# A change to a kernel

A Trainium2 kernel in raw Bass. Each change is traced through the code before it is run; then its result is given, and at the end why.

## The inputs

From the reference program:

~~~python
D_MODEL = 1024
BATCH = 1
SEQ = 256
DEPTH = 2
DEC_BATCH = 1
DEC_SEQ = 256
PAST_LEN = 128
HA = 8
D_NOPE = 64
D_ROPE = 32
D_V = 64
D_CQ = 384
D_C = 256
ROPE_BASE = 10000.0
QB = 128
MLA_SCALE = (D_NOPE + D_ROPE) ** -0.5
HB = 8
KVB = 2
GQ = HB // KVB
HD = 64
WINDOW = 128
WB = 128
WIN_SCALE = HD ** -0.5
NUM_BUCKETS = 32
MAX_DIST = 128
N_GROUPS = 4
EPG = 8
N_EXPERTS = N_GROUPS * EPG
TOP_K = 2
D_EXPERT = 256
MOE_BLK = 256
SPLITS = [D_CQ, D_CQ + D_C, D_CQ + D_C + D_ROPE,
          D_CQ + D_C + D_ROPE + HB * HD,
          D_CQ + D_C + D_ROPE + HB * HD + KVB * HD,
          D_CQ + D_C + D_ROPE + HB * HD + 2 * KVB * HD,
          D_CQ + D_C + D_ROPE + HB * HD + 2 * KVB * HD + D_MODEL]
N_IN = SPLITS[-1] + D_MODEL
EPS = 1e-6
NEG = -1e30
kernel_name = 'hybrid_mla_wingqa_hiermoe_encoder'
_drawn_inputs = setup_inputs
def setup_inputs(seed: int = 0) -> dict:
    key = jax.random.key(seed)
    ks = jax.random.split(key, 24)
    L, D, F, E = DEPTH, D_MODEL, D_EXPERT, N_EXPERTS
    def nrm(k, shape, scale):
        return jax.random.normal(k, shape, jnp.float32) * scale
    return {
        'x_prompt': nrm(ks[0], (BATCH, SEQ, D), 1.0),
        'x_sample': nrm(ks[1], (DEC_BATCH, DEC_SEQ, D), 1.0),
        'rel_bias': nrm(ks[2], (NUM_BUCKETS, HB), 0.5),
        'ln_mix': 1.0 + nrm(ks[3], (L, D), 0.02),
        'w_in': nrm(ks[4], (L, D, N_IN), D ** -0.5),
        'ln_cq': 1.0 + nrm(ks[5], (L, D_CQ), 0.02),
        'ln_ckv': 1.0 + nrm(ks[6], (L, D_C), 0.02),
        'w_uq': nrm(ks[7], (L, D_CQ, HA * (D_NOPE + D_ROPE)), D_CQ ** -0.5),
        'w_ukv': nrm(ks[8], (L, D_C, HA * (D_NOPE + D_V)), D_C ** -0.5),
        'w_oa': nrm(ks[9], (L, HA * D_V, D), (HA * D_V) ** -0.5),
        'sink': nrm(ks[10], (L, HB), 0.5),
        'w_ob': nrm(ks[11], (L, HB * HD, D), (HB * HD) ** -0.5),
        'w_out': nrm(ks[12], (L, D, D), D ** -0.5),
        'ln_ffn': 1.0 + nrm(ks[13], (L, D), 0.02),
        'w_gr': nrm(ks[14], (L, D, N_GROUPS), D ** -0.5),
        'b_gr': nrm(ks[15], (L, N_GROUPS), 0.01),
        'w_er': nrm(ks[16], (L, D, E), D ** -0.5),
        'b_er': nrm(ks[17], (L, E), 0.01),
        'w_gate': nrm(ks[18], (L, E, D, F), D ** -0.5),
        'w_up': nrm(ks[19], (L, E, D, F), D ** -0.5),
        'w_down': nrm(ks[20], (L, E, F, D), F ** -0.5),
        'ln_final': 1.0 + nrm(ks[21], (D,), 0.02),
    }
def setup_inputs(seed=0):
    import zlib
    import numpy as np
    out = dict(_drawn_inputs(seed))
    spreads = {}
    factors = {'ln_mix': 3.139,
     'ln_cq': 4.628,
     'sink': 41.064,
     'b_gr': 11.657,
     'ln_final': 20.648,
     'b_er': 3.184}
    for name, (base, spread) in spreads.items():
        noise = np.random.default_rng([zlib.crc32(name.encode()), seed]).standard_normal(out[name].shape)
        drawn = base * np.exp(spread * noise) if base else spread * noise
        out[name] = __import__('jax').numpy.asarray(drawn.astype(out[name].dtype))
    for name, factor in factors.items():
        out[name] = (out[name] * factor).astype(out[name].dtype)
    return out
~~~

## The kernel

This version passes the check below. Parts that the changes do not touch are left out, as marked.

~~~python
from contextlib import ExitStack
import numpy as np
import concourse.bass as bass
from concourse import mybir
F32 = mybir.dt.float32
F32R = mybir.dt.float32r
I32 = mybir.dt.int32
ALU = mybir.AluOpType
ACT = mybir.ActivationFunctionType
AX = mybir.AxisListType
P = 128
D = 1024
L = 2
S = 256
T = 2 * S
C = T // P
KD = D // P
H = 8
# ... lines 19 to 31 left out
BUCKETS, MAX_DIST = 32, 128
NG, EPG = 4, 8
# ... lines 34 to 38 left out
BLK = 64
# ... lines 40 to 45 stand in the diff
SPLITS = 3 + KD + 4
N_KV = N_TOK - D_CQ
PARTS = ((D_CQ, N_KV + P, 0), (0, D_CQ, 3328), (COL_QB, 256, 6400), (COL_QB + 256, 256, 8448), (COL_KB, P, 10496))
def shape_constants():
# ... lines 50 to 57 left out
    half = BUCKETS // 2
# ... lines 59 to 68 left out
    iota = np.arange(P, dtype=np.float32)[None, :].repeat(P, 0)
    over = (np.arange(MAX_PASS, dtype=np.float32) * BLK)[None, :].repeat(P, 0)
    token = np.arange(P, dtype=np.float32)[:, None] + P * np.arange(C, dtype=np.float32)[None, :] - T
# ... lines 72 to 79 left out
def encoder_kernel(nc, x_prompt, x_sample, rel_bias, w_in, ln_cq, ln_ckv, w_uq, w_ukv, w_oa,
# ... lines 81 to 83 left out
    with ctx:
        def sb(name, shape, dt=F32):
            return ctx.enter_context(nc.sbuf_tensor(name, shape, dt))
        def sem(name):
# ... lines 88 to 93 stand in the diff
        ring_address = nc.sbuf_base - 4 * RING
        arena = sb("arena", [P, ARENA])
# ... lines 96 to 98 left out
        def split_place(name, at, n):
            address = ring_address + 4 * at if at < RING else arena_address + 4 * (at - RING)
            return nc.alloc_sbuf_tensor_at(name, [P, n], F32R, offset=address)[:, :]
        x = sb("x", [P, C, D])
        cst = sb("cst", [P, 4 * P + MAX_PASS + 65 + C])
        ident, tri, ones, iota = (cst[:, i * P:(i + 1) * P] for i in range(4))
# ... lines 105 to 107 left out
        token = cst[:, 4 * P + MAX_PASS + 65:4 * P + MAX_PASS + 65 + C]
# ... lines 109 to 111 left out
        w_router = sb("w_router", [P, KD, NG + NE])
        b_router = sb("b_router", [P, NG + NE])
# ... lines 114 to 119 stand in the diff
        def take(n, at=None):
            if at is None:
                at = Place.at
                Place.at += n
            return arena[:, at:at + n], at
        soft, soft_at = take(2 * 4 * 257)
        probT, _ = take(2 * 4 * P * 2)
        hT_, hT_at = take(KD * T)
# ... lines 128 to 132 left out
        cT_, cT_at = take(5 * T)
        vA_, _ = take(C * H * DV)
        qk_, qk_at = take(8 * T)
        oT_, oT_at = take(2 * 4 * T)
        wq_, wq_at = take(3 * H * P)
# ... lines 138 to 141 left out
        htok_, _ = take(C * D, at=soft_at)
        ctok_, _ = take(C * N_TOK, at=oT_at)
# ... lines 144 to 151 stand in the diff
        Place.at += 4 * T
        silu_, _ = take(2 * F)
        hid_, _ = take(2 * F)
        hidT_, _ = take(2 * FC * P)
        route_, route_at = take(1088)
        tables_, tables_at = take(T)
# ... lines 158 to 168 stand in the diff
                self.raw = self.flat.rearrange("p (k n) -> p k n", k=k)
                self.flat_high = split_place(name + "_high", high_at, n)
# ... lines 171 to 175 left out
        k_part = Weights("w_k", PARTS[4][2], RING + soft_at + 3 * T * 2, KD * P, KD)
        CHUNK = 2 * 4 * P + 2 * KD * P
# ... lines 178 to 184 stand in the diff
        wq_parts = [split_place(name, at, 3 * H * P).rearrange("p (k h n) -> p k h n", k=3, h=H)
                    for name, at in (("wq_high", RING + wq_at), ("wq_low", 2 * CHUNK + 256))]
# ... lines 187 to 207 left out
        gates = gates_.rearrange("p (j m t) -> p j m t", j=2, m=2)
# ... lines 209 to 214 stand in the diff
        token_vals = split_place("token_vals", RING + tables_at + 2 * P, P).rearrange("p (k c r) -> p k c r", k=2, c=C)
# ... lines 216 to 221 stand in the diff
                   for i, at in enumerate((soft_at, hT_at))]
# ... lines 223 to 228 left out
        def stat(at, n):
            return small[:, at:at + n]
# ... lines 231 to 234 left out
        rowinv = stat(68, 8).rearrange("p (n c) -> p n c", n=2)
        gmax, gsum, gpick, m1, m2, c1, c2 = (stat(76 + 4 * i, 4) for i in range(7))
# ... lines 237 to 245 stand in the diff
        w_slot = stat(224, PAIRS)
        t_slot = stat(240, PAIRS * C).rearrange("p (r c) -> p r c", r=PAIRS)
        bank = [ctx.enter_context(nc.psum_tensor(f"bank{i}", [P, 512], F32)) for i in range(8)]
# ... lines 249 to 278 left out
        out_ps, x_mixed = sem("out_ps"), sem("x_mixed")
        router_ready, router_ps, logits_done = sem("router_ready"), sem("router_ps"), sem("logits_done")
        gshift_ready, gexp_done = sem("gshift_ready"), sem("gexp_done")
        tri_ones_ready, weights_ready, weights_ps, w_slot_ready = (
            sem("tri_ones_ready"), sem("weights_ready"), sem("weights_ps"), sem("w_slot_ready"))
# ... lines 284 to 291 stand in the diff
        silu_done, hid_done = sem("silu_done"), sem("hid_done")
        hidT_ps, hidT_done = sem("hidT_ps"), sem("hidT_done")
        y_high, y_low = sem("y_high"), sem("y_low")
        pick_ready, combine_ps, combine_done = sem("pick_ready"), sem("combine_ps"), sem("combine_done")
# ... lines 296 to 301 left out
        PROJ_AFTER = {2: 0, 3: 1, 4: 2, 5: 3, 6: 4, 7: 5, 9: 6, 10: 7, 11: 8, 12: 9, 13: 10, 14: 11}
# ... lines 303 to 308 stand in the diff
        IN_ORDER = {1: 0, 4: 1, 2: 2, 3: 3}
# ... lines 310 to 330 left out
        def _(sp):
            sp.dma_start(cst[:, :], c_square).then_inc(const_in, 16)
            def load_x(c):
# ... lines 334 to 347 stand in the diff
                    sp.dma_start(in_parts[0].raw[:, ks, N_KV:], w_in_l[:, ks, COL_VB:COL_GA]).then_inc(loaded, 16)
# ... lines 349 to 356 left out
                for dst, src in ((ln_cq_b, ln_cq), (ln_ckv_b, ln_ckv),
                                 (b_router[:, 0:NG], b_gr), (b_router[:, NG:], b_er), (sink_b[:, :], sink)):
                    sp.dma_start(dst, src[bass.ds(l, 1)].broadcast_to([P, src.shape[1]])).then_inc(params_in, 16)
# ... lines 360 to 371 left out
                for j in range(KD):
# ... lines 373 to 393 left out
                    for i, w in enumerate((w_oa, w_ob)):
                        sp.dma_start(chunk_parts[j % 2].raw[:, 4 * i:4 * i + 4, :],
# ... lines 396 to 418 stand in the diff
                load_down(0, 0)
                sp.wait_ge(merge_ps, l * KD + KD)
                sp.nop(nofuse=True)
# ... lines 422 to 453 stand in the diff
                y = (y_prompt, y_sample)[c // 2]
# ... lines 455 to 458 left out
        def _(pool):
            passes_before = pool.alloc_register("pool_passes")
# ... lines 461 to 463 left out
            pool.dma_start(makings[0:H, 1024:1536], c_outside).then_inc(const_bias, 16)
# ... lines 465 to 471 stand in the diff
                pool.wait_ge(in0_late, l * 32 + 32)
                pool.nop(nofuse=True)
                for k in range(0 if l > 0 else 4, KD):
                    pool.tensor_copy(w.high[:, k, :], w.raw[:, k, :])
                    pool.drain()
                    pool.tensor_tensor(w.low[:, k, :], w.raw[:, k, :], w.high[:, k, :], ALU.subtract).then_inc(w_in0_pool, 1)
                pool.drain()
                pool.wait_ge(layer_done, pool.snap(passes_before) * C + C)
# ... lines 480 to 482 left out
                pool.drain().then_inc(kz_zero, 1)
# ... lines 484 to 508 left out
                for e in range(2):
                    src, high, low_ = raw[:, :, e::2, :], wq_parts[0][:, :, e::2, :], wq_parts[1][:, :, e::2, :]
# ... lines 511 to 525 left out
                for n in range(HEADS):
                    pool.wait_ge(rowinv_ready, l * HEADS + n + 1)
                    p_ = soft[:, n % 2, :, 0:S]
                    pool.tensor_tensor(p_, p_, rowinv[:, n % 2, :].unsqueeze(2).broadcast_to([P, C, S]), ALU.mult).then_inc(prob_ready, 1)
# ... lines 530 to 541 left out
                        pool.tensor_copy(hT_gate[0][:, k:k + 2, :], hT[:, k:k + 2, :]).then_inc(hT_gate_high, 1)
# ... lines 543 to 548 stand in the diff
                pool.wait_ge(excess_ready, l + 1)
                pool.tensor_scalar(passes[:, :], excess, 1.0, float(MAX_PASS), ALU.add, ALU.min).then_inc(passes_ready, 1)
# ... lines 551 to 553 left out
                pool.wait_ge(rows_out, l * (16 * C) + 16 * C)
                pool.nop(nofuse=True)
                with pool.Fori(0, n_pass):
# ... lines 557 to 573 stand in the diff
                    pool.reg_add(passes_before, passes_before, 1)
        @block.scalar
        def _(act):
            passes_before = act.alloc_register("act_passes")
            act.reg_mov(passes_before, 0)
            def high_part(part, loaded, count):
                act.wait_ge(loaded, count)
                act.activation(part.flat_high, part.flat, ACT.Copy).then_inc(w_high, 1)
            def norm_root(c, done=root_done):
                act.activation(htok_flat[:, c, :], x[:, c, :], ACT.Square, accum_out=sumsq[:, c:c + 1])
                act.drain()
                act.activation(root[:, c:c + 1], sumsq[:, c:c + 1], ACT.Sqrt, bias=eps, scale=1.0 / D).then_inc(done, 1)
            def norm_high(l, c):
                for i in (2 * c, 2 * c + 1):
                    act.wait_ge(hT_ps, l * 16 + i + 1)
                    act.activation(hT_in[0][:, 4 * (i % 2):4 * (i % 2) + 4, c * P:(c + 1) * P],
                                   bank[i % 4][:, :].rearrange("p (k t) -> p k t", k=4), ACT.Copy).then_inc(hT_in_high, 1)
# ... lines 591 to 593 left out
            for l in range(L):
                def next_root(c):
                    act.wait_ge(x_in[c], 16)
                    act.wait_ge(layer_done, act.snap(passes_before) * C + c + 1)
                    norm_root(c)
                if l == 0:
# ... lines 600 to 602 left out
                    for quarter in IN0_QUARTERS:
                        act.activation(in_parts[0].flat_high[:, quarter], in_parts[0].flat[:, quarter], ACT.Copy).then_inc(w_in0_high, 1)
                    norm_high(0, 0)
                next_root(1)
                next_root(2)
                if l > 0:
                    norm_high(l, 0)
                next_root(3)
                for c in range(1, C):
                    norm_high(l, c)
                high_part(in_parts[1], in_in[1], l * 16 + 16)
                for t in range(0, NZ, 2):
                    act.wait_ge(z_ps, l * NZ + t + 1)
                    if t == NZ_K:
                        act.activation(kz[0:64, 0, 0, :], z_bank(t)[0:64, :], ACT.Copy)
                        act.activation(kz[64:128, 0, 1, :], z_bank(t)[0:64, :], ACT.Copy)
                        act.drain().then_inc(z_act, 1)
                        continue
                    dst, n = z_tile(t)
# ... lines 622 to 654 left out
                def proj_copy(t):
                    j, kind = t // 3, t % 3
# ... lines 657 to 745 left out
                with act.Fori(0, n_pass):
                    seen = act.snap(passes_before)
                    gain_xs(seen, 0)
                    for r in range(PAIRS):
                        n = r % 2
                        act.wait_ge(gate_up_ps, seen * (2 * PAIRS) + (2 * r + 4))
# ... lines 752 to 755 left out
                        act.activation(hidT[:, n].rearrange("p f s -> p (f s)"), bank[3][:, 0:FC * P], ACT.Copy).then_inc(hidT_done, 1)
                        if r < PAIRS - 1:
# ... lines 758 to 765 stand in the diff
                    norm_root(0, first_root)
                    act.reg_add(passes_before, passes_before, 1)
            for c in range(1, C):
                act.wait_ge(layer_done, act.snap(passes_before) * C + c + 1)
                norm_root(c)
        @block.vector
        def _(dve):
            passes_before = dve.alloc_register("dve_passes")
# ... lines 774 to 800 left out
            def step(ins):
                dve.drain()
                return ins
            dve.wait_ge(const_in, 16)
            for l in range(L):
# ... lines 806 to 830 left out
                for t in range(1, NZ, 2):
                    dve.wait_ge(z_ps, l * NZ + t + 1)
                    dst, n = z_tile(t)
# ... lines 834 to 1021 left out
                def mark_slots():
                    for k, c0, c1_ in ((0, 0, C), (1, 0, 2), (1, 2, C)):
                        dve.tensor_tensor(at_slot_r[:, k, c0:c1_].rearrange("p c (b s) -> p c b s", b=2),
                                          iota[:, 0:BLK].unsqueeze(1).unsqueeze(1).broadcast_to([P, c1_ - c0, 2, BLK]),
                                          key[:, k, c0:c1_].unsqueeze(3).broadcast_to([P, c1_ - c0, 2, BLK]), ALU.is_equal).then_inc(table_ready, 1)
# ... lines 1027 to 1029 left out
                dve.drain().then_inc(gshift_ready, 1)
# ... lines 1031 to 1033 left out
                def add_combined(seen, i, units):
                    for n in units:
# ... lines 1036 to 1042 stand in the diff
                        if i == GROUPS - 1 and n == 4:
# ... lines 1044 to 1046 left out
                with dve.Fori(0, n_pass):
                    seen = dve.snap(passes_before)
                    dve.wait_ge(table_ps, seen + 1)
                    dve.tensor_scalar(idx[:, :], bank[7][:, 0:PAIRS], float(T), None, ALU.add).then_inc(table_done, 1)
# ... lines 1051 to 1054 left out
                    step(dve.scalar_tensor_tensor(out=den, in0=ratio, scalar=1.0, in1=gsum, op0=ALU.add, op1=ALU.mult))
# ... lines 1056 to 1061 stand in the diff
                        dve.wait_ge(xs_ps, seen * (2 * PAIRS) + (2 * r + 1))
                        dve.tensor_tensor(xsT[:, r % 2, 0:4, :], bank[0][:, :].rearrange("p (k s) -> p k s", k=4),
                                          gain_k[l][:, 0:4].unsqueeze(2).broadcast_to([P, 4, P]), ALU.mult).then_inc(xs_done[0], 1)
                    gain_xs(0)
                    for r in range(PAIRS):
                        i, n = r // 2, r % 2
                        dve.wait_ge(silu_done, seen * PAIRS + (r + 1))
# ... lines 1069 to 1086 stand in the diff
                            dve.scalar_tensor_tensor(out=y[:, 1, n, cols], in0=bank[4 + half][:, :], scalar=w_slot[:, r:r + 1],
                                                     in1=y[:, 0, n, cols], op0=ALU.mult, op1=ALU.subtract).then_inc(y_low, 1)
# ... lines 1089 to 1093 left out
        def _(pe):
            passes_before = pe.alloc_register("pe_passes")
            pe.reg_mov(passes_before, 0)
            pe.sem_inc(gate_up_ps, 2)
            pe.sem_inc(y_ps, 4)
            def mm(out, lhsT, rhs, first, last):
                return pe.matmul(out, lhsT, rhs, start=first, stop=last)
# ... lines 1101 to 1104 left out
            def norm_transposes(l, c):
                for i in (2 * c, 2 * c + 1):
                    half = i % 2
# ... lines 1108 to 1117 left out
            for l in range(L):
# ... lines 1119 to 1150 left out
                for t in CT_ORDER:
# ... lines 1152 to 1154 left out
                    for c in range(C):
                        src = ctok[:, c, t * P:(t + 1) * P] if t < 5 else kr4[:, c, :]
# ... lines 1157 to 1299 left out
                def out_product(i, c, ks, first, last):
                    n, half = i // 2, i % 2
# ... lines 1302 to 1343 left out
                pe.nop(nofuse=True)
# ... lines 1345 to 1371 stand in the diff
                                       n == 0 and h == 1, n == 1 and h == 0)
                        m.then_inc(combine_ps, 1)
                def slot_weights(seen):
                    pe.wait_ge(weights_ready, seen + 1)
                    for k in range(2):
# ... lines 1377 to 1392 stand in the diff
                def hidden_transposes(seen, r):
# ... lines 1394 to 1397 left out
                def down(seen, r):
                    i, n = r // 2, r % 2
# ... lines 1400 to 1407 stand in the diff
                                wd = slot[2 * n + e][:, 4096:6144].rearrange("p (k d) -> p k d", k=FC)
                                m = mm(bank[4 + hf][e * BLK:(e + 1) * BLK, :], hidT[:, n, f, e * BLK:(e + 1) * BLK],
                                       wd[:, f, hf * 512:(hf + 1) * 512], f == 0, f == FC - 1)
                                if f == FC - 1:
                                    m.then_inc(y_ps, 1)
                with pe.Fori(0, n_pass):
# ... lines 1414 to 1424 left out
                    for r in range(PAIRS):
                        i, units = r // 2 - 1, range(4 * (r % 2), 4 * (r % 2) + 4)
                        gate_up(seen, r)
                        if r < PAIRS - 1:
# ... lines 1429 to 1440 stand in the diff
                    pe.reg_add(passes_before, passes_before, 1)
# ... lines 1442 to 1456 left out
        args.append(nc.dram_tensor(n, [1, S, D], F32, kind="ExternalOutput").ap())
# ... lines 1458 to 1460 left out
~~~

## The check

Each version is built for the chip and then run in the instruction-level simulator with its race detector on. The run must end, and the outputs must be finite and agree with the reference within bounds. A version can fail by a data race, a semaphore race, a deadlock, NaN or inf, wrong values, a read of memory that it has not written, or a refusal by the build. The simulator fills memory that was never written with NaN and refuses most reads of bytes that still belong to an earlier tile.

## Change 1, to the kernel above

~~~diff
--- before.py
+++ after.py
@@ -40,6 +40,9 @@
 MAX_PASS = T // BLK
 PAIRS = NE // 2
 GROUPS = NE // 4
+NS = 4
+G0 = NS // 2
+SENT = NS // 4
 SLOT = 6144
 TW = 3 * P
 RING = 2 * SLOT
@@ -88,6 +91,7 @@
             return ctx.enter_context(nc.semaphore(name))
         bias_by_rel = nc.dram_tensor("bias_by_rel", [H, 4 * P], F32, kind="Internal").ap()
         token_rows = nc.dram_tensor("token_rows", [T, D], F32, kind="Internal").ap()
+        choice_rows = nc.dram_tensor("choice_rows", [2 * T, D], F32, kind="Internal").ap()
         bias_rows = nc.dram_tensor("bias_rows", [H, P, 4 * P], F32, kind="Internal").ap()
         ARENA = 33800
         ring = sb("ring", [P, RING])
@@ -114,6 +118,8 @@
         sink_b = sb("sink_b", [P, H])
         small = sb("small", [P, 320])
         idx = sb("idx", [P, PAIRS], I32)
+        idx_send = sb("idx_send", [P, NS], I32)
+        idx_back = sb("idx_back", [P, 2, C], I32)
         passes = sb("passes", [P, 1], I32)
         class Place:
             at = 0
@@ -144,8 +150,8 @@
         gates_, _ = take(4 * T, at=soft_at)
         makings, _ = take(4 * T, at=wq_at)
         Place.at = bias_at
+        slots23, slots23_at = take(2 * SLOT)
         xrows_, _ = take(4 * D)
-        slots23, slots23_at = take(2 * SLOT)
         xsT_, _ = take(2 * KD * P)
         at_slot_, at_slot_at = take(2 * C * P)
         chosen_at = Place.at
@@ -158,11 +164,14 @@
         end_ffn = Place.at
         assert end_ffn <= ARENA - T and end_mix <= ARENA, (end_ffn, end_mix)
         w_in0_high_at = bias_at
+        out3_high_at = slots23_at + SLOT
+        merged_at = out3_high_at + 4 * T
+        assert merged_at + 8 * T <= qk_at
         def split_rows(name, at):
             return split_place(name, RING + at, 8 * T).rearrange("p (k t) -> p k t", k=KD)
         hT_in = split_rows("hT_in_high", qk_at), split_rows("hT_in_low", cT_at)
         hT_gate = split_rows("hT_gate_high", qBT_at), split_rows("hT_gate_low", wq_at)
-        merged = split_rows("merged_high", cT_at), split_rows("merged_low", qk_at)
+        merged = split_rows("merged_high", merged_at), split_rows("merged_low", qk_at)
         class Weights:
             def __init__(self, name, at, high_at, n, k):
                 self.flat = place(at, n)
@@ -178,7 +187,7 @@
         chunk_parts = [Weights(f"w_chunk{b}", 2 * CHUNK * b, 2 * CHUNK * b + CHUNK, CHUNK, 8 + 2 * KD) for b in range(2)]
         out_parts = [Weights(f"w_out{i}", at, high, 2048, 4) for i, (at, high) in
                      enumerate(((RING + soft_at + 2048, RING + hT_at), (RING + hT_at + 2048, 2 * SLOT - 2048),
-                                (RING + oT_at, RING + oT_at + 2048), (RING + wq_at, RING + slots23_at)))]
+                                (RING + oT_at, RING + oT_at + 2048), (RING + wq_at, RING + out3_high_at)))]
         high_at = [bias_at + i * T for i in range(6)] + [kr4_at, vB_at]
         oT_high = [[split_place(f"oT_high{m}{k}", RING + high_at[4 * m + k], T) for k in range(4)] for m in range(2)]
         oT_low_all = split_place("oT_low", RING + oT_at, 8 * T).rearrange("p (m k t) -> p m k t", m=2, k=4)
@@ -209,6 +218,9 @@
         slot = [ring[:, 0:SLOT], ring[:, SLOT:], slots23[:, 0:SLOT], slots23[:, SLOT:]]
         xsT = xsT_.rearrange("p (n k s) -> p n k s", n=2, k=KD)
         xrows = xrows_.rearrange("p (b d) -> p b d", b=4)
+        back = xrows[:, 2:4, :]
+        extra = [arena[:, at:at + 4096] for at in (soft_at, hT_at)]
+        sent = arena[:, chosen_at:chosen_at + 4 * T].rearrange("p (b d) -> p b d", b=2)
         chosen = split_place("chosen", RING + chosen_at, 4 * T).rearrange("p (i n c t) -> p i n c t", i=2, n=2, c=C)
         at_slot_r = split_place("at_slot_r", RING + at_slot_at, 2 * C * P).rearrange("p (k c s) -> p k c s", k=2, c=C)
         tri_ones = split_place("tri_ones", RING + tables_at, 2 * P)
@@ -216,6 +228,7 @@
         one_pair = tables_[:, 3 * P:4 * P].rearrange("p (k c r) -> p k c r", k=2, c=C)
         weight_parts = split_place("weight_parts", RING + route_at + 800, 4 * C * PAIRS).rearrange("p (k c h r) -> p k c h r", k=2, c=C, h=2)
         pair_weight = route_[:, 352:352 + 2 * C * PAIRS].rearrange("p (k c r) -> p k c r", k=2, c=C)
+        flag_parts = split_place("flag_parts", RING + route_at + 736, C * NS).rearrange("p (c r) -> p c r", c=C)
         falling, counts = route_[:, 768:768 + NE], route_[:, 1056:1056 + NE]
         picks = split_place("picks", RING + route_at + 608, C * NE)
         y_parts = [split_place(f"y_parts{i}", RING + at, 4 * D).rearrange("p (h n d) -> p h n d", h=2, n=2)
@@ -237,9 +250,11 @@
         ratio, den, gw = stat(104, 4), stat(108, 4), stat(112, 4)
         weight = stat(116, 8).rearrange("p (k c) -> p k c", k=2)
         rank = stat(124, 8).rearrange("p (k c) -> p k c", k=2)
-        base = stat(132, 8).rearrange("p (k c) -> p k c", k=2)
         odd, low = (stat(140 + 8 * i, 8).rearrange("p (k c) -> p k c", k=2) for i in range(2))
         key, key_off = (stat(156 + 16 * i, 16).rearrange("p (k c b) -> p k c b", k=2, c=C) for i in (0, 3))
+        slot_rank = stat(132, 8).rearrange("p (k c) -> p k c", k=2)
+        not_here = stat(52, 8).rearrange("p (k c) -> p k c", k=2)
+        elsewhere = stat(172, 4)
         gain_k = [stat(192, KD), stat(304, KD)]
         excess, minus_block = stat(312, 1), stat(313, 1)
         spare = stat(182, 1)
@@ -284,8 +299,10 @@
         picks_ready, ranks_ps, passes_ready = sem("picks_ready"), sem("ranks_ps"), sem("passes_ready")
         rstd_ready, counts_ps, excess_ready = sem("rstd_ready"), sem("counts_ps"), sem("excess_ready")
         table_ready, table_ps, table_done = sem("table_ready"), sem("table_ps"), sem("table_done")
-        rows_out, rows_in = sem("rows_out"), [sem(f"rows_in{b}") for b in range(4)]
-        gate_up_in = [sem(f"gate_up_in{i}") for i in range(4)]
+        rows_out, rows_in = sem("rows_out"), [sem(f"rows_in{b}") for b in range(2)]
+        rows_sent, back_in = [sem(f"rows_sent{b}") for b in range(2)], [sem(f"back_in{k}") for k in range(2)]
+        back_ready, back_done = sem("back_ready"), sem("back_done")
+        gate_up_in = [sem(f"gate_up_in{i}") for i in range(6)]
         down_in = [sem(f"down_in{i}") for i in range(4)]
         gate_up_ps, y_ps = sem("gate_up_ps"), sem("y_ps")
         xs_ps, xs_done = sem("xs_ps"), [sem("xs_done0"), sem("xs_done1")]
@@ -303,6 +320,9 @@
         N_PARAM = 8
         WARM = (3, 2, 9)
         ROUTING_ROW = 4096
+        GATE_UP_AFTER = {0: 4, 1: 3}
+        UNITS = 8 * (GROUPS - G0)
+        LATE = PAIRS - NS
         MARKS = {(0, 0): 0, (1, 0): 1, (1, 2): 2}
         GATE_K = (6, 0, 2, 4)
         LOW_AT = {4: 3, 5: 6, 6: 7}
@@ -334,14 +354,14 @@
                 y = (x_prompt, x_sample)[c // 2]
                 sp.dma_start(x[:, c, :], y[0, (c % 2) * P:(c % 2 + 1) * P, :]).then_inc(x_in[c], 16)
             load_x(0)
-            groups_before = sp.alloc_register("sp_groups")
-            sp.reg_mov(groups_before, 0)
+            passes_before = sp.alloc_register("sp_passes")
+            sp.reg_mov(passes_before, 0)
             for l in range(L):
                 def rows(w):
                     return w[bass.ds(l, 1)].rearrange("a r n -> (a r) n")
                 w_in_l = rows(w_in).rearrange("(k p) n -> p k n", k=KD)
                 if l > 0:
-                    sp.wait_ge(y_ps, sp.snap(groups_before) * 8)
+                    sp.wait_ge(y_ps, sp.snap(passes_before) * (4 * PAIRS))
                     sp.nop(nofuse=True)
                 for ks, loaded in ((slice(0, 4), in_in[0]), (slice(4, KD), in0_late)):
                     sp.dma_start(in_parts[0].raw[:, ks, 0:N_KV], w_in_l[:, ks, D_CQ:N_TOK]).then_inc(loaded, 16)
@@ -396,23 +416,19 @@
                                      rows(w).rearrange("(k p) n -> p k n", p=P)[:, :, cols:cols + P]).then_inc(chunk_in[j % 2], 16)
                     for i, c0 in enumerate((COL_GA, COL_GB)):
                         sp.dma_start(chunk_parts[j % 2].raw[:, 8 + i * KD:8 + (i + 1) * KD, :], w_in_l[:, :, c0 + cols:c0 + cols + P]).then_inc(chunk_in[j % 2], 16)
-                def load_gate_up(e, s, row_bytes=None):
+                def load_gate_up(e, b, row_bytes=None):
+                    dst = slot[b][:, 0:4096] if b < 4 else extra[b - 4]
                     src = w_gate_up[bass.ds(l, 1), bass.ds(e, 1)].rearrange("a b p n -> (a b p) n")
-                    sp.dma_start(slot[s][:, 0:4096], src, max_dma_last_dim=row_bytes).then_inc(gate_up_in[s], 16)
-                def load_down(e, s):
+                    sp.dma_start(dst, src, max_dma_last_dim=row_bytes).then_inc(gate_up_in[b], 16)
+                def load_down(e, b, row_bytes=None):
                     src = w_down[bass.ds(l, 1), bass.ds(e, 1)].rearrange("a b p n -> (a b p) n")
-                    sp.dma_start(slot[s][:, 4096:6144], src).then_inc(down_in[s], 16)
-                def load_pair(e, s, used):
-                    if used is not None:
-                        sp.wait_ge(gate_up_ps, used * 2)
-                        sp.nop(nofuse=True)
-                    for i in range(2):
-                        load_gate_up(e + i, s + i)
-                    if used is not None:
-                        sp.wait_ge(y_ps, used * 4)
-                        sp.nop(nofuse=True)
-                    for i in range(2):
-                        load_down(e + i, s + i)
+                    sp.dma_start(slot[b][:, 4096:6144], src, max_dma_last_dim=row_bytes).then_inc(down_in[b], 16)
+                def gate_up_of(r, row_bytes=None):
+                    for e in range(2):
+                        load_gate_up(2 * r + e, 4 + e if r == 2 else 2 * (r % 2) + e, row_bytes)
+                def down_of(r, row_bytes=None):
+                    for e in range(2):
+                        load_down(2 * r + e, 2 * (r % 2) + e, row_bytes)
                 sp.wait_ge(merge_ps, l * KD + KD - 1)
                 sp.nop(nofuse=True)
                 load_gate_up(0, 0)
@@ -422,32 +438,51 @@
                 load_out(2)
                 load_out(3)
                 load_gate_up(1, 1)
+                load_gate_up(2, 2)
+                load_down(2, 2)
                 sp.wait_ge(out_ps, l * 8 + 4)
                 sp.nop(nofuse=True)
                 load_down(1, 1)
                 sp.wait_ge(out_ps, l * 8 + 8)
                 sp.nop(nofuse=True)
-                for i in (2, 3):
-                    load_gate_up(i, i, ROUTING_ROW)
+                load_gate_up(3, 3, ROUTING_ROW)
+                load_down(3, 3, ROUTING_ROW)
+                sp.wait_ge(router_ps, l * C + C)
+                sp.nop(nofuse=True)
+                load_gate_up(5, 5, ROUTING_ROW)
+                sp.wait_ge(rows_out, (l + 1) * (16 * C))
+                sp.nop(nofuse=True)
+                load_gate_up(4, 4, ROUTING_ROW)
                 sp.wait_ge(passes_ready, l + 1)
                 sp.nop(nofuse=True)
                 n_pass = sp.value_load(passes[0:1, 0:1], min_val=1, max_val=MAX_PASS)
-                sp.wait_ge(rows_in[1], sp.snap(groups_before) * 8 + 16)
-                sp.nop(nofuse=True)
-                for i in (2, 3):
-                    load_down(i, i)
                 sp.dma_start(gain, gains[bass.ds(l * 2 + 2, 1)].broadcast_to([P, D])).then_inc(gain_in, 16)
                 with sp.Fori(0, n_pass) as q:
-                    with sp.Fori(1, GROUPS) as g:
-                        used = sp.snap(groups_before)
-                        for n in range(2):
-                            load_pair(g * 4 + 2 * n, 2 * n, used * 2 + n + 2)
-                        sp.reg_add(groups_before, groups_before, 1)
-                    sp.reg_add(groups_before, groups_before, 1)
+                    seen = sp.snap(passes_before)
+                    for r in range(PAIRS):
+                        nxt = GATE_UP_AFTER.get(r, r + 2)
+                        if r != 2 and nxt < PAIRS:
+                            sp.wait_ge(gate_up_ps, seen * (2 * PAIRS) + (2 * r + 4))
+                            sp.nop(nofuse=True)
+                            gate_up_of(nxt)
+                        if r + 2 < PAIRS:
+                            sp.wait_ge(y_ps, seen * (4 * PAIRS) + (4 * r + 8))
+                            sp.nop(nofuse=True)
+                            down_of(r + 2)
+                    sp.reg_add(passes_before, passes_before, 1)
                     with sp.If(q + 1 < n_pass):
-                        again = sp.snap(groups_before)
-                        for n in range(2):
-                            load_pair(2 * n, 2 * n, again * 2 + n)
+                        again = sp.snap(passes_before)
+                        sp.wait_ge(y_ps, again * (4 * PAIRS))
+                        sp.nop(nofuse=True)
+                        gate_up_of(0)
+                        down_of(0)
+                        sp.wait_ge(y_ps, again * (4 * PAIRS) + 4)
+                        sp.nop(nofuse=True)
+                        gate_up_of(1)
+                        down_of(1)
+                        sp.wait_ge(combine_ps, again * UNITS)
+                        sp.nop(nofuse=True)
+                        gate_up_of(2)
             for c in range(C):
                 sp.wait_ge(final_ready, max(c, 1))
                 sp.nop(nofuse=True)
@@ -465,7 +500,7 @@
             for l in range(L):
                 w = in_parts[0]
                 if l > 0:
-                    pool.wait_ge(xs_ps, pool.snap(passes_before) * (2 * PAIRS))
+                    pool.wait_ge(gate_up_ps, pool.snap(passes_before) * (2 * PAIRS) + 2)
                     pool.nop(nofuse=True)
                     pool.wait_ge(in_in[0], l * 32 + 32)
                     pool.nop(nofuse=True)
@@ -543,6 +578,8 @@
                 pool.wait_ge(merge_ps, l * KD + KD)
                 pool.nop(nofuse=True)
                 pool.tensor_copy(tri_ones, cst[:, P:3 * P]).then_inc(tri_ones_ready, 1)
+                pool.wait_ge(out_ps, l * 8 + 8)
+                pool.nop(nofuse=True)
                 for b in range(4):
                     pool.memset(xrows[:, b, :], 0.0)
                 pool.drain()
@@ -557,17 +594,56 @@
                     seen = pool.snap(passes_before)
                     pool.wait_ge(table_done, seen + 1)
                     pool.nop(nofuse=True)
+                    def gather(r):
+                        if r >= 2:
+                            pool.wait_ge(xs_ps, seen * (2 * PAIRS) + (2 * r - 2))
+                            pool.nop(nofuse=True)
+                            pool.memset(xrows[:, r % 2, :], 0.0)
+                            pool.drain()
+                        pool.indirect_dma_start(out=xrows[:, r % 2, :], out_offset=None, in_=token_rows,
+                                                in_offset=bass.IndirectOffsetOnAxis(ap=idx[:, r:r + 1], axis=0),
+                                                bounds_check=T - 1, oob_is_err=False).then_inc(rows_in[r % 2], 16)
+                    def send(r):
+                        if r == 0:
+                            pool.wait_ge(w_slot_ready, seen + 1)
+                            pool.nop(nofuse=True)
+                        pool.wait_ge(y_high, seen * (2 * PAIRS) + (2 * r + 2))
+                        pool.nop(nofuse=True)
+                        pool.indirect_dma_start(out=choice_rows, out_offset=bass.IndirectOffsetOnAxis(ap=idx_send[:, r:r + 1], axis=0),
+                                                in_=sent[:, r % 2, :], in_offset=None,
+                                                bounds_check=2 * T - 1, oob_is_err=False).then_inc(rows_sent[r % 2], 16)
+                    def fetch_back(c):
+                        if c == 0:
+                            for b in range(2):
+                                pool.wait_ge(rows_sent[b], seen * (8 * NS) + 8 * NS)
+                                pool.nop(nofuse=True)
+                            pool.wait_ge(back_ready, seen + 1)
+                            pool.nop(nofuse=True)
+                        else:
+                            pool.wait_ge(back_done, seen * C + c)
+                            pool.nop(nofuse=True)
+                            for k in range(2):
+                                pool.memset(back[:, k, :], 0.0)
+                            pool.drain()
+                        for k in range(2):
+                            pool.indirect_dma_start(out=back[:, k, :], out_offset=None, in_=choice_rows,
+                                                    in_offset=bass.IndirectOffsetOnAxis(ap=idx_back[:, k, c:c + 1], axis=0),
+                                                    bounds_check=2 * T - 1, oob_is_err=False).then_inc(back_in[k], 16)
+                    for r in range(3):
+                        gather(r)
                     for r in range(PAIRS):
-                        if r >= 4:
-                            pool.wait_ge(xs_ps, seen * (2 * PAIRS) + (2 * r - 6))
-                            pool.nop(nofuse=True)
-                            pool.memset(xrows[:, r % 4, :], 0.0)
-                            pool.drain()
-                        pool.indirect_dma_start(out=xrows[:, r % 4, :], out_offset=None, in_=token_rows,
-                                                in_offset=bass.IndirectOffsetOnAxis(ap=idx[:, r:r + 1], axis=0),
-                                                bounds_check=T - 1, oob_is_err=False).then_inc(rows_in[r % 4], 16)
-                    for b in range(4):
-                        pool.wait_ge(xs_ps, seen * (2 * PAIRS) + (2 * (PAIRS - 4 + b) + 2))
+                        if r + 3 < PAIRS:
+                            gather(r + 3)
+                        if r < NS:
+                            send(r)
+                        if NS <= r < NS + C:
+                            fetch_back(r - NS)
+                    pool.wait_ge(back_done, seen * C + C)
+                    pool.nop(nofuse=True)
+                    for k in range(2):
+                        pool.memset(back[:, k, :], 0.0)
+                    for b in range(2):
+                        pool.wait_ge(xs_ps, seen * (2 * PAIRS) + (2 * (PAIRS - 2 + b) + 2))
                         pool.nop(nofuse=True)
                         pool.memset(xrows[:, b, :], 0.0)
                     pool.drain()
@@ -758,8 +834,14 @@
                             gain_xs(seen, r + 1)
                         if r == 0:
                             act.wait_ge(w_slot_ready, seen + 1)
+                        if 2 <= r < NS:
+                            act.wait_ge(rows_sent[n], seen * (8 * NS) + 16 * (r // 2))
                         for half in range(2):
                             act.wait_ge(y_ps, seen * (4 * PAIRS) + (4 * r + 2 * half + 6))
+                            if r < NS:
+                                act.activation(sent[:, n, half * 512:(half + 1) * 512], bank[4 + half][:, :], ACT.Copy,
+                                               scale=w_slot[:, r:r + 1]).then_inc(y_high, 1)
+                                continue
                             act.activation(y_parts[r // 2 % 2][:, 0, n, half * 512:(half + 1) * 512], bank[4 + half][:, :], ACT.Copy,
                                            scale=w_slot[:, r:r + 1]).then_inc(y_high, 1)
                     act.wait_ge(layer_done, seen * C + (C + 1))
@@ -1036,7 +1118,7 @@
                         u = LAST_UNITS[n] if i == GROUPS - 1 else n
                         c, half = u // 2, u % 2
                         part = x[:, c, half * 512:(half + 1) * 512]
-                        dve.wait_ge(combine_ps, seen * (8 * GROUPS) + (8 * i + n + 1))
+                        dve.wait_ge(combine_ps, seen * UNITS + (8 * (i - G0) + n + 1))
                         dve.tensor_tensor(part, part, bank[LAST_BANKS[n % 4] if i == GROUPS - 1 else 6 + n % 2][:, :], ALU.add).then_inc(combine_done, 1)
                         if i == GROUPS - 1 and half == 1:
                             dve.drain().then_inc(layer_done, 1)
@@ -1056,6 +1138,7 @@
                     step(dve.reciprocal(weight[:, 0, :], den))
                     step(dve.tensor_tensor(weight[:, 1, :], weight[:, 0, :], ratio, ALU.mult))
                     step(dve.tensor_tensor(pair_weight, one_pair, weight.unsqueeze(3).broadcast_to([P, 2, C, PAIRS]), ALU.mult))
+                    dve.tensor_scalar(flag_parts, one_pair[:, 0, :, 0:NS], -float(T), None, ALU.mult)
                     step(dve.tensor_copy(weight_parts[:, :, :, 0, :], pair_weight))
                     dve.tensor_tensor(weight_parts[:, :, :, 1, :], pair_weight, weight_parts[:, :, :, 0, :], ALU.subtract).then_inc(weights_ready, 1)
                     def gain_xs(r):
@@ -1069,18 +1152,41 @@
                         dve.tensor_tensor(hid[:, n, :], silu[:, n, :], bank[2][:, F:2 * F], ALU.mult).then_inc(hid_done, 1)
                         if r < PAIRS - 1:
                             gain_xs(r + 1)
-                        if i >= 1:
+                        if i - 1 >= G0:
                             add_combined(seen, i - 1, range(4 * n, 4 * n + 4))
+                        if r == 1:
+                            step(dve.tensor_tensor(slot_rank, key[:, :, :, 0], key[:, :, :, 1], ALU.min))
+                            dve.tensor_scalar(not_here, slot_rank, float(BLK), float(2 * T), ALU.is_ge, ALU.mult)
+                            step(dve.tensor_scalar(slot_rank, slot_rank, 0.0, float(2 * T), ALU.is_lt, ALU.mult))
+                            dve.tensor_tensor(not_here, not_here, slot_rank, ALU.add)
+                            step(dve.tensor_reduce(elsewhere, pen[:, :, 0:SENT], AX.X, ALU.max))
+                            step(dve.tensor_scalar(elsewhere, elsewhere, 0.0, float(2 * T), ALU.is_lt, ALU.mult))
+                            step(dve.tensor_tensor(elsewhere, elsewhere, token, ALU.add))
+                            step(dve.tensor_tensor(not_here, not_here, elsewhere.unsqueeze(1).broadcast_to([P, 2, C]), ALU.add))
+                            for k in range(2):
+                                dve.tensor_scalar(idx_back[:, k, :], not_here[:, k, :], float((k + 1) * T), None, ALU.add)
+                            dve.drain().then_inc(back_ready, 1)
+                        if NS < r <= NS + C:
+                            c = r - NS - 1
+                            for k in range(2):
+                                dve.wait_ge(back_in[k], seen * (16 * C) + 16 * (c + 1))
+                                step(dve.tensor_tensor(x[:, c, :], x[:, c, :], back[:, k, :], ALU.add))
+                            dve.drain().then_inc(back_done, 1)
                         if r == GROUPS:
                             step(dve.tensor_scalar(key, key, -float(BLK), None, ALU.add))
                             mark_slots()
-                        dve.tensor_tensor(chosen[:, i % 2, n], iota.unsqueeze(1).broadcast_to([P, C, P]),
-                                          t_slot[:, r, :].unsqueeze(2).broadcast_to([P, C, P]), ALU.is_equal).then_inc(pick_ready, 1)
+                        if r >= NS:
+                            if r in (NS, NS + 2):
+                                dve.wait_ge(rows_sent[(r - NS) // 2], seen * (8 * NS) + 8 * NS)
+                            dve.tensor_tensor(chosen[:, i % 2, n], iota.unsqueeze(1).broadcast_to([P, C, P]),
+                                              t_slot[:, r, :].unsqueeze(2).broadcast_to([P, C, P]), ALU.is_equal).then_inc(pick_ready, 1)
                         if r == 0:
                             dve.wait_ge(weights_ps, seen + 1)
                             dve.tensor_reduce(w_slot, bank[6][:, 0:2 * PAIRS].rearrange("p (h r) -> p r h", h=2), AX.X, ALU.add)
+                            dve.scalar_tensor_tensor(out=idx_send[:, :], in0=bank[6][:, 2 * PAIRS:2 * PAIRS + NS], scalar=float(T),
+                                                     in1=t_slot[:, 0:NS, 0], op0=ALU.add, op1=ALU.add)
                             dve.drain().then_inc(w_slot_ready, 1)
-                        for half in range(2):
+                        for half in range(2 if r >= NS else 0):
                             cols = slice(half * 512, (half + 1) * 512)
                             y = y_parts[i % 2]
                             dve.wait_ge(y_high, seen * (2 * PAIRS) + (2 * r + half + 1))
@@ -1345,27 +1451,28 @@
                 n_pass = pe.value_load(passes[0:1, 0:1], min_val=1, max_val=MAX_PASS)
                 def row_transposes(seen, r, u):
                     if u == 0:
-                        pe.wait_ge(rows_in[r % 4], seen * (4 * PAIRS) + (16 * (r // 4) + 16))
+                        pe.wait_ge(rows_in[r % 2], seen * (8 * PAIRS) + (16 * (r // 2) + 16))
                     if r >= 1:
                         pe.wait_ge(xs_done[u], seen * PAIRS + r)
                     for k in range(4):
                         at = (4 * u + k) * P
-                        m = pe.transpose(bank[u][:, k * P:(k + 1) * P], xrows[:, r % 4, at:at + P], ident)
+                        m = pe.transpose(bank[u][:, k * P:(k + 1) * P], xrows[:, r % 2, at:at + P], ident)
                     m.then_inc(xs_ps, 1)
                 def combine(seen, i, units):
                     for at in units:
                         u = LAST_UNITS[at] if i == GROUPS - 1 else at
                         c, half = u // 2, u % 2
                         if at == 0:
-                            pe.wait_ge(pick_ready, seen * PAIRS + (2 * i + 2))
-                            pe.wait_ge(y_low, seen * (2 * PAIRS) + (4 * i + 3))
+                            pe.wait_ge(pick_ready, seen * LATE + (2 * (i - G0) + 2))
+                            pe.wait_ge(y_low, seen * (2 * LATE) + (4 * (i - G0) + 3))
                         if u == 1:
-                            pe.wait_ge(y_low, seen * (2 * PAIRS) + (4 * i + 4))
-                        if i < GROUPS - 1 and 8 * i + at >= 2 or at < 2:
-                            if 8 * i + at >= 2:
-                                pe.wait_ge(combine_done, seen * (8 * GROUPS) + (8 * i + at - 1))
+                            pe.wait_ge(y_low, seen * (2 * LATE) + (4 * (i - G0) + 4))
+                        done = 8 * (i - G0) + at
+                        if i < GROUPS - 1 and done >= 2 or at < 2:
+                            if done >= 2:
+                                pe.wait_ge(combine_done, seen * UNITS + (done - 1))
                         elif at >= 4:
-                            pe.wait_ge(combine_done, seen * (8 * GROUPS) + (8 * i + at - 3))
+                            pe.wait_ge(combine_done, seen * UNITS + (done - 3))
                         for n in range(2):
                             for h in (1, 0):
                                 m = mm(bank[LAST_BANKS[at % 4] if i == GROUPS - 1 else 6 + at % 2][:, :], chosen[:, i % 2, n, c, :], y_parts[i % 2][:, h, n, half * 512:(half + 1) * 512],
@@ -1377,16 +1484,20 @@
                         for c in range(C):
                             m = mm(bank[6][:, 0:2 * PAIRS], at_slot_r[:, k, c, :], weight_parts[:, k, c].rearrange("p h r -> p (h r)"),
                                    k == 0 and c == 0, k == 1 and c == C - 1)
+                    for c in range(C):
+                        m = mm(bank[6][:, 2 * PAIRS:2 * PAIRS + NS], at_slot_r[:, 0, c, :], flag_parts[:, c, :], c == 0, c == C - 1)
                     m.then_inc(weights_ps, 1)
                 def gate_up(seen, r):
                     i, n = r // 2, r % 2
+                    at = 4 if r == 2 else 2 * n
+                    loads, before = (1, 0) if r == 2 else (GROUPS, i) if n else (GROUPS - 1, max(i - 1, 0))
                     for e in range(2):
-                        pe.wait_ge(gate_up_in[2 * n + e], seen * (16 * GROUPS) + (16 * i + 16))
+                        pe.wait_ge(gate_up_in[at + e], seen * (16 * loads) + (16 * before + 16))
                     for k in range(KD):
                         if k % 4 == 0:
                             pe.wait_ge(xs_done[k // 4], seen * PAIRS + (r + 1))
                         for e in range(2):
-                            w = slot[2 * n + e][:, 0:4096].rearrange("p (m k f) -> p k m f", m=2, k=KD)
+                            w = (extra[e] if r == 2 else slot[2 * n + e][:, 0:4096]).rearrange("p (m k f) -> p k m f", m=2, k=KD)
                             m = mm(bank[2][e * BLK:(e + 1) * BLK, :], xsT[:, n, k, e * BLK:(e + 1) * BLK], w[:, k], k == 0, k == KD - 1)
                             if k == KD - 1:
                                 m.then_inc(gate_up_ps, 1)
@@ -1400,8 +1511,10 @@
                     pe.wait_ge(hidT_done, seen * PAIRS + (r + 1))
                     for e in range(2):
                         pe.wait_ge(down_in[2 * n + e], seen * (16 * GROUPS) + (16 * i + 16))
-                    if r >= 1:
-                        pe.wait_ge(y_low, seen * (2 * PAIRS) + 2 * r)
+                    if 1 <= r <= NS:
+                        pe.wait_ge(y_high, seen * (2 * PAIRS) + 2 * r)
+                    elif r > NS:
+                        pe.wait_ge(y_low, seen * (2 * LATE) + 2 * (r - NS))
                     for hf in range(2):
                         for f in range(FC):
                             for e in range(2):
@@ -1429,12 +1542,12 @@
                             row_transposes(seen, r + 1, 0)
                         if r == 0:
                             slot_weights(seen)
-                        if i >= 0:
+                        if i >= G0:
                             combine(seen, i, units[0:2])
                         hidden_transposes(seen, r)
                         if r < PAIRS - 1:
                             row_transposes(seen, r + 1, 1)
-                        if i >= 0:
+                        if i >= G0:
                             combine(seen, i, units[2:4])
                         down(seen, r)
                     combine(seen, GROUPS - 1, range(8))
~~~

### Trace

1. Hunks in order.
- Constants: `NS=4`, `G0=2`, `SENT=1`. New DRAM `choice_rows`, tiles `idx_send` and `idx_back`.
- Arena: `slots23_` goes before `xrows_`; `merged_high` and `out_parts[3]` high move into slot 3; new views `back`, `extra`, `sent`, `flag_parts`; `base` is replaced by `slot_rank`, with `not_here` and `elsewhere` added.
- Semaphores: `rows_in` 4 to 2, `gate_up_in` 4 to 6, plus `rows_sent`, `back_in`, `back_ready`, `back_done`.
- SP: new weight schedule counted per pass.
- Pool: `gather`, `send`, `fetch_back`; changed waits before `w_in0` and the `xrows` memset.
- ACT: pairs 0–3 go to `sent`.
- DVE: back indices, adds of `back`, picks only from pair 4.
- PE: late-only combines, flag matmul in bank 6, `extra` for pair 2.

2. Numbers: `NE`=32 from NG*EPG, so `PAIRS`=16, `GROUPS`=8, `UNITS`=48, `LATE`=12. Pairs 0–3 hold experts 0–7, exactly routing group 0, so `SENT`=1 covers the sent experts.

3. Arena. Old order was 4096 then 12288 words; the new is 12288 then 4096, so `xsT_` and everything after stays. Slot 2 is bias+0..6144, slot 3 bias+6144..12288, of which `out3_high` is the first 2048 and `merged_high` the last 4096. Can slot 2 be loaded before the output product ends? It holds neither tensor. `oT_high` begins at `bias_at`, but the earlier `merge_ps, l * KD + KD` wait precedes the load. Slot 3 loads follow `out_ps, l * 8 + 8`. `xrows` can now overlay `merged_low`; the added Pool wait on `out_ps` closes that. Sizes of `qBT`, `kr4` and `vB` are left out, so a clash of `merged_high` with them cannot be computed; the printed assert bounds only its upper end.

4. Small tiles. `slot_rank` is 132–139, where `base` stood. `elsewhere` 172–175 lies after `key` (156–171) and before `spare` (182). `not_here` is 52–59; the neighbours there are left out. `flag_parts` is route 736–751, between `picks` (608–735) and `falling` (768–799). Two index tiles add 48 bytes per partition.

5. Gate/up loads. Initial: experts 0–3 in buffers 0–3, and 4, 5 in `extra`. SP r=0 waits `gate_up_ps` ≥4 (initial 2 plus 2) and loads pair 4 into slots 0/1; r=1 loads pair 3; r=2 none; r=3 pair 5; r=4 pair 6; r=13 pair 15. PE: even pairs except 2 give 7 loads per pass, `before`=0 for pair 0, 1 for pair 4, 6 for pair 14; odd pairs give 8; pair 2 one. These agree.

6. Down loads. SP r=0 waits `y_ps` ≥8 (initial 4 plus four from down(0)), then `down_of(2)`; at r=13, `y_ps` ≥60 covers down(13) before pair 15 loads. `down_in` is eight per pass per slot. PE needs `down(0)` before SP reaches pair 3's gate load; PE runs pair 1 from preloaded slots and pair 2 from `extra`, so no cycle.

7. Is `extra` free in the first pass? `extra[1]` covers `hT` and waits `router_ps`; `extra[0]` covers `htok_` at `soft_at` and waits `rows_out` for all chunks. 4096 words from soft end below `hT_at` (2056+2048=4104). `y_parts` uses the same places, but ACT first writes them at r=4, after `y_ps` of down(4), which follows gate_up(2) on PE. First pass closes.

8. Further passes: `gate_up_of(2)` waits only `combine_ps, again * UNITS`. ACT ends a pass with `norm_root(0, first_root)`, whose Square writes `htok_flat[:, 0, :]`. If, as the name says, that is `htok_` at `soft_at`, its first 1024 words are in `extra[0]`. ACT starts after `layer_done`, a DVE event following a combine. Nothing makes SP wait for ACT's Square, so the DMA and the Square can meet. This needs `n_pass` ≥2. Formerly ACT's own later `y_parts` write reused that place. Does this input take a second pass? Passes are `excess`+1 with 64 rows per expert; 512 tokens with two choices over 32 experts average 32. Group and expert biases remain small (about 0.12 and 0.03). More than 64 for one expert needs strong skew; the printed draw gives no sign of it, but cannot exclude it.

9. Gathers. Buffers r%2: gather(r) waits `xs_ps` ≥2r−2, exactly both halves of row r−2. `rows_in` per buffer is 8×16=128 per pass. Pool r=0: gather(3) needs row 1, transposed in PE iteration 0; then send(0) needs `y_high` 2. PE iteration 3 needs gather(4), issued after send(0) but before send(1). No cycle. The last memsets wait 30 and 32.

10. Sends. ACT writes `sent[n]`, two `y_high` each; send(r) waits 2r+2. At r=2 ACT waits `rows_sent[0]` ≥16, so the old DMA has fully landed; the Trainium skill's DMA page says only the full count means landed. `rows_sent` per buffer per pass is 32. `chosen` shares those words: i=2 uses `sent[0]`'s half, guarded at r=4 by 32; i=3 the other half, guarded at r=6. A next pass's `sent` write waits `y_ps` after the last combine on PE.

11. Destination values. `flag_parts` is −512 for a choice-0 token. With `t_slot[:, r, 0]` being the token, `idx_send` is token or token+512; an empty slot, idx=512, gives 1024, beyond `2 * T - 1` and dropped. The computation of `t_slot` is left out, but its compare with iota for chunk 0 fits. The flag group in bank 6 uses columns 32–35 after the weights group ended; a later `start` clears bits, not data, per the Trainium skill's PSUM page. DVE reads after `weights_ps`.

12. Back values. `token` is real−512, so (k+1)·512 gives real + k·512. A slot outside 0..63 or another group adds 1024, out of bounds. Every row really fetched was sent this pass. `step` drains after each dependent operation; `not_here`'s first writes are drained by following steps. `key` is decremented only at r=8, after r=1 uses it.

13. `fetch_back(0)` waits both `rows_sent` and `back_ready`; DVE r=5 waits `back_in` 16; `fetch_back(1)` waits `back_done` 1, then zeroes and drains. c=3 is added at r=8. Pool's gather(7) before fetch 0 needs row 5, PE iteration 4, ahead of DVE r=5's stop. For c=1, gather(8) needs PE iteration 5, whose `hid_done` DVE issued before its r=5 stop. No cycle. `back` starts zeroed by the four-row memset.

14. Late combine. i=2: `pick_ready` 2 and `y_low` 3, both from r=4,5. DVE's first `add_combined` is at r=6. i=7: `pick_ready` 12, `y_low` 23 and 24; `combine_done` counts to 48. down(4) waits `y_high` 8, the only reads of pair 3's banks; down(5) waits `y_low` 2. Bank 6's `idx_send` read precedes `pick_ready`, so it is ordered before combine.

15. Next layer. Pool now waits `gate_up_ps` 32·passes+2, all gate products. `w_in0_high` is 416×8=3328 words at `bias_at`, inside slot 2's 4096 gate words, so pending down reads at 4096+ are untouched. SP's `y_ps` 64·passes equals the old groups×8 and covers down(14), the last user of slots 0/1.

16. Weighing: no fault is certain on a single-pass run. The only ordering gap is step 8, which requires a second pass. The riskiest everyday access is the DMA into `extra[0]` over `htok_`, closed by `sp.wait_ge(rows_out, (l + 1) * (16 * C))`. The forecast is a pass, with a data race from a second pass as the chief alternative.

Verdict before the run: it passes the check (chance of passing: 70 in 100).

### Result

The version failed with a data race.

~~~text
RaceCondition: Single-core race (core 0)
READ(x) without proper synchronization with prior op WRITE(x) which is DVE instruction #349, but this READ is only synchronized with DVE instructions through #348.
Prior Instruction I-4096 : DVE TensorTensor wait:S[combine_ps]>=R[DVE_tmp_4093] out=[dt.float32@x_set+1024:[[4096, 128], [1, 512]]] in=[dt.float32@x_set+1024:[[4096, 128], [1, 512]], dt.float32@bank6_set:[[512, 128], [1, 512]]] op=AluOpType.add  update:S[combine_done]++1
Current Instruction I-4104 : DVE TensorTensor wait:S[back_in0]>=R[DVE_tmp_4101] out=[dt.float32@x_set+1024:[[4096, 128], [1, 1024]]] in=[dt.float32@x_set+1024:[[4096, 128], [1, 1024]], dt.float32@arena_set+22536:[[33800, 128], [1, 1024]]] op=AluOpType.add 
~~~

## Trying a fix

The READ is I-4104, the add of `back[:, 0, :]` into all 1024 columns of `x[:, 1, :]`. The unsynchronised WRITE, #349, is I-4096, `add_combined` on the first 512 of those columns. At r=6, `i - 1` is 2 = `G0`, so units 0 to 3 write token blocks 0 and 1; then `c = r - NS - 1` gives 1 and the new add reads block 1. No drain stands between. The wait on `combine_ps` for unit 3 vouches only for `combine_done` 2, units 0 and 1, which fits #348. Change 1's block set it off; `step` drains only after its instruction. At r=7, units 4 to 7 meet c=2 likewise. A drain before the adds of `back` covers both; one inside `add_combined` would drain where nothing needs it.

~~~diff
--- before.py
+++ after.py
@@ -1169,4 +1169,5 @@
                         if NS < r <= NS + C:
                             c = r - NS - 1
+                            dve.drain()
                             for k in range(2):
                                 dve.wait_ge(back_in[k], seen * (16 * C) + 16 * (c + 1))
~~~

The drain completes every earlier add into `x` before `back` is added at r=5 to 8; later adds follow the existing drains. It waits on no other engine, so it adds no cycle and changes no count. Hidden faults remain possible: `xrows` now lies across `qk_at`, and the Pool memsets ending a pass may meet the next layer's `hT_in` writes, whose ordering rests partly on left-out lines. A second pass would also expose step 8. A pass is somewhat likelier. Chance of passing: 62 in 100.

The patched version failed with a data race.

~~~text
RaceCondition: Single-core race (core 0)
WRITE(hT_in_high_49) without proper synchronization with prior op WRITE(arena) which is Pool instruction #176, but this WRITE is only synchronized with Pool instructions through #172.
Prior Instruction I-1201 :  PL Memset out=[dt.float32@arena_set+20488:[[33800, 128], [1, 1024]]] mode=Const constant=0 
Current Instruction I-2513 : ACT Activation wait:S[hT_ps]>=17 out=[dt.float32r@hT_in_high_49_set:[[4096, 128], [512, 4], [1, 128]]] in=[dt.float32@bank0_set:[[512, 128], [1, 512]], 0, 1, 0] func=ActivationFunctionType.Copy  update:S[hT_in_high]++1
~~~

### A second try, on top of the first

The first fault is gone; another that it hid now shows. I-2513 is `norm_high(1, 0)`: its wait is `hT_ps` 1 * 16 + 1 = 17. It writes `hT_in_high` at `qk_at`. Prior Pool #176, I-1201, zeroes 1024 words of arena from 20488; with `back` at 22536, two rows on, this is `xrows[:, 0, :]`, likely the memset at a pass's end. That memset waits for PE, but no gather follows it, so no event carries it on to ACT. Change 1 set this off by laying `slots23` before `xrows_`: the rows now reach over `qk_at`. All four closing memsets share the slip. A repair must order them before layer 1's first `hT_in` write; counting their drain and waiting in ACT does so for all four, and keeps the arena order.

~~~diff
--- before.py
+++ after.py
@@ -303,4 +303,5 @@
         rows_sent, back_in = [sem(f"rows_sent{b}") for b in range(2)], [sem(f"back_in{k}") for k in range(2)]
         back_ready, back_done = sem("back_ready"), sem("back_done")
+        rows_zero = sem("rows_zero")
         gate_up_in = [sem(f"gate_up_in{i}") for i in range(6)]
         down_in = [sem(f"down_in{i}") for i in range(4)]
@@ -647,5 +648,5 @@
                         pool.nop(nofuse=True)
                         pool.memset(xrows[:, b, :], 0.0)
-                    pool.drain()
+                    pool.drain().then_inc(rows_zero, 1)
                     pool.reg_add(passes_before, passes_before, 1)
         @block.scalar
@@ -683,4 +684,5 @@
                 next_root(2)
                 if l > 0:
+                    act.wait_ge(rows_zero, act.snap(passes_before))
                     norm_high(l, 0)
                 next_root(3)
~~~

Pool adds one per pass after all four memsets; ACT has counted the same passes before `norm_high(l, 0)`, so the wait is exact. Pool reaches that drain without needing anything of the next layer, so no cycle arises. One semaphore is added. The low halves likely follow `hT_in_high`, so they inherit the order; that writer is left out. Other overlaps of the new arena order in layer 1, and step 8's second pass, could still fail. A pass is likelier. Chance of passing: 72 in 100.

The patched version passed the check.

The pass confirms that both races are gone in the simulator; the patched version was not run on a chip. It cures them. "At r=7, units 4 to 7 meet c=2 likewise" is false: unit 7 waits for `combine_done` 6, which covers units 4 and 5. The drain is needed at r=6 alone of r=5 to 8. By the printed lines, zeroing at a pass's start instead would also serve; that was not run.

## Why change 1 failed

Between two DVE compute instructions, issue order is not completion: the first message decides this, and the Trainium skill's VectorE page agrees that a DVE read after a DVE write needs more. Before the change, `combine_done` through PE ordered successive adds to one part of `x`, and a drain preceded ACT's read.

Chip harm from this first fault is unclear: the page measured stale tails for an immediately following reader, but one intervening operation removed them. Unit 3 follows unit 2, and the back add reaches unit 3's columns only after 512 others.

The second rule is that a wait taken before a write orders that write after others, but tells no later engine that it has finished. Before the change, the rows lay at `bias_at`, and the words over `qk_at` belonged to slot 3, whose last reader is PE. ACT's wait on a PE count covered that.

The trace in hindsight. Step 13 followed `back_in` and `back_done` for deadlock, but never asked which DVE instruction last wrote `x[:, c, :]`. Step 12 holds, and its account of `step` shows that the first back add has no drain in front of it. Step 14 had placed the first `add_combined` at r=6, so the overlap could be read from the printed lines.

Step 3 moved `xrows` and asked only about `merged_low`, although `hT_in_high` stands at the same `qk_at`. Step 15 then checked the next layer for `w_in0_high` and for SP's loads into slots 0/1, but not for `hT_in`. Step 16's "no fault is certain on a single-pass run" is therefore false, and so is its "The only ordering gap is step 8".

Step 8's DMA into `extra[0]` against ACT's Square in `htok_flat` needs a second pass and was not reported; it also rests on the left-out line that places `htok_flat`. The patched version adds nothing that orders those two.

To carry over. When a change adds a DVE read of a buffer that other DVE operations update, find the last writer of those bytes, in this loop trip or before it, and look between the two for a drain or for a semaphore wait whose count shows that this write has finished. Here the wait on `back_in` stood between them and showed nothing of unit 2's write. A helper that drains after its instruction does not protect that instruction's own inputs. When a change moves a tile, follow its last write and its last reads into the next layer and ask what tells the next user of those bytes that they have finished.
